# A change to a kernel

A Trainium2 kernel in Tile. Each change is traced through the code before it is run; then its result is given, and at the end why.

## The inputs

From the reference program:

~~~python
D_MODEL = 2048
BATCH = 1
SEQ = 512
DEPTH = 1
CHUNK = 64
N_META = 16
HEAD_DIM = 128
D_ATTN = D_MODEL // 2
ATTN_HEADS = D_ATTN // HEAD_DIM
POOL_WINDOWS = (2, 4, 8, 16)
N_POOL_GROUPS = len(POOL_WINDOWS)
D_POOL = D_MODEL // 2
POOL_GROUP_DIM = D_POOL // N_POOL_GROUPS
D_FF = 11 * D_MODEL // 4
CONV_WIDTH = 3
Q_BLOCK = 128
EPS = 1e-6
SPLIT_SIZES = (D_ATTN, D_ATTN, D_ATTN, ATTN_HEADS, D_POOL, D_MODEL, D_MODEL)
SPLIT_IDX = tuple(int(i) for i in np.cumsum(SPLIT_SIZES)[:-1])
D_IN = sum(SPLIT_SIZES)
F_OFF = 3 * D_ATTN
kernel_name = 'hybrid_fox_pool_convffn'
_drawn_inputs = setup_inputs
def setup_inputs(seed: int = 0) -> dict:
    key = jax.random.key(seed)
    ks = jax.random.split(key, 18)
    f32 = jnp.float32
    nrm = lambda k, shape, s: jax.random.normal(k, shape, f32) * s
    gain = lambda k, n: jnp.ones((DEPTH, n), f32) + nrm(k, (DEPTH, n), 0.02)
    b_in = nrm(ks[4], (DEPTH, D_IN), 0.02)
    f_bias = jax.random.uniform(ks[5], (DEPTH, ATTN_HEADS), f32, 1.0, 5.0)
    b_in = b_in.at[:, F_OFF:F_OFF + ATTN_HEADS].add(f_bias)
    return {
        'x': nrm(ks[0], (BATCH, SEQ, D_MODEL), 1.0),
        'meta_tokens': nrm(ks[1], (N_META, D_MODEL), 1.0),
        'mix_pre_g': gain(ks[2], D_MODEL),
        'w_in': nrm(ks[3], (DEPTH, D_MODEL, D_IN), D_MODEL ** -0.5),
        'b_in': b_in,
        'w_attn_o': nrm(ks[6], (DEPTH, D_ATTN, D_MODEL), D_ATTN ** -0.5),
        'pool_w': nrm(ks[7], (DEPTH, N_POOL_GROUPS, POOL_GROUP_DIM, POOL_GROUP_DIM), POOL_GROUP_DIM ** -0.5),
        'pool_scale': jnp.ones((DEPTH, D_POOL), f32) + nrm(ks[8], (DEPTH, D_POOL), 0.1),
        'w_pool_o': nrm(ks[9], (DEPTH, D_POOL, D_MODEL), D_POOL ** -0.5),
        'w_out': nrm(ks[10], (DEPTH, D_MODEL, D_MODEL), D_MODEL ** -0.5),
        'mix_post_g': gain(ks[11], D_MODEL),
        'ffn_pre_g': gain(ks[12], D_MODEL),
        'w_ffn_up': nrm(ks[13], (DEPTH, D_MODEL, 2 * D_FF), D_MODEL ** -0.5),
        'ffn_conv_w': nrm(ks[14], (DEPTH, CONV_WIDTH, 2 * D_FF), CONV_WIDTH ** -0.5),
        'ffn_conv_b': nrm(ks[15], (DEPTH, 2 * D_FF), 0.02),
        'w_ffn_down': nrm(ks[16], (DEPTH, D_FF, D_MODEL), D_FF ** -0.5),
        'ffn_post_g': gain(ks[17], D_MODEL),
    }
def setup_inputs(seed=0):
    import zlib
    import numpy as np
    out = dict(_drawn_inputs(seed))
    spreads = {}
    factors = {'mix_pre_g': 2.981,
     'mix_post_g': 3.519,
     'ffn_pre_g': 3.493,
     'ffn_conv_b': 3.475,
     'ffn_post_g': 4.884}
    for name, (base, spread) in spreads.items():
        noise = np.random.default_rng([zlib.crc32(name.encode()), seed]).standard_normal(out[name].shape)
        drawn = base * np.exp(spread * noise) if base else spread * noise
        out[name] = __import__('jax').numpy.asarray(drawn.astype(out[name].dtype))
    for name, factor in factors.items():
        out[name] = (out[name] * factor).astype(out[name].dtype)
    return out
~~~

## The kernel

This version passes the check below.

~~~python
from contextlib import ExitStack
import concourse.bass as bass
import concourse.tile as tile
from concourse import mybir
from concourse._compat import with_exitstack
F32 = mybir.dt.float32
F32R = mybir.dt.float32r
AF = mybir.ActivationFunctionType
OP = mybir.AluOpType
AX = mybir.AxisListType
PSUM = bass.MemoryType.PSUM
DRAM = bass.MemoryType.DRAM
RAW, HI, LO = 5, 4, 4
P = 128
D = 2048
KT = D // P
META = 16
SEQ = 512
L = META + SEQ
T0 = META - 2
NT = L - T0
NA = 258
NB = 256
HB = T0 + NA
H = 8
DFF = 5632
FT = DFF // P
GRP = 4
NG = FT // GRP
EPS = 1e-6
NEG = -1e30
SCALE = P ** -0.5
C_BIN = 0
C_G = [64, 80, 96, 112]
C_W = 128
C_B = C_W + 3 * 88
C_PS = C_B + 88
C_BF = C_PS + 8
C_N = C_BF + 1
def f32(ap):
    return ap.bitcast(F32)
@with_exitstack
def block(ctx, tc, xT, win, wf, wao, wpw, wpo, wout, wup, wdn, consts, out):
    nc = tc.nc
    ctx.enter_context(tc.manual_schedule())
    act, dve, pool, pe = nc.scalar, nc.vector, nc.gpsimd, nc.tensor
    cp = ctx.enter_context(tc.tile_pool(name="const", bufs=1))
    fp = ctx.enter_context(tc.tile_pool(name="act", bufs=70))
    wp = ctx.enter_context(tc.tile_pool(name="wts", bufs=2))
    sp = ctx.enter_context(tc.tile_pool(name="small", bufs=4))
    pp = ctx.enter_context(tc.tile_pool(name="psum", bufs=2, space=PSUM))
    dp = ctx.enter_context(tc.tile_pool(name="dram", bufs=1, space=DRAM))
    def F(name, dt=F32, n=L):
        return fp.tile([P, n], dt, name=name, tag="F")
    def mm_ps(name):
        return pp.tile([P, 1024], F32, name=name, tag="mm", bufs=3)
    def s_ps(name):
        return pp.tile([P, 512], F32, name=name, tag="s", bufs=2)
    cs = cp.tile([P, C_N], F32, name="cs")
    def col(i, n=1):
        return cs[:, i:i + n]
    order = []
    for h in range(H):
        order += [("in", h), ("in", 8 + h), ("in", 16 + h)]
    LAG = 4
    for i in range(16 + LAG):
        if i < 16:
            order.append(("in", 32 + i))
        if i >= LAG and (i - LAG) % 2 == 0:
            order.append(("ao", (i - LAG) // 2))
    order += [("in", 24 + j) for j in range(8)]
    LAG2 = 2
    for i in range(16 + LAG2):
        if i < 16:
            order.append(("in", 48 + i))
        if i == 0:
            order.append(("pw",))
        if i >= LAG2 and (i - LAG2) % 2 == 0:
            order.append(("po", (i - LAG2) // 2))
    order += [("out", i) for i in range(16)] * 2
    NH = 5
    ups = lambda f0, f1: [("up", s * FT + f) for f in range(f0, f1) for s in (0, 1)]
    order += ups(0, NH) * 2
    for g in range(NG):
        if g + 1 < NG:
            order += ups(max(NH, (g + 1) * GRP), (g + 2) * GRP)
        order += [("dn", g, m) for m in range(4)]
    srcs = {
        "in": lambda m: win[m], "ao": lambda c: wao[c], "pw": lambda: wpw, "po": lambda c: wpo[c],
        "out": lambda m: wout[m], "up": lambda m: wup[m], "dn": lambda g, m: wdn[g, m],
    }
    raws, ready = [], []
    at = {"load": 0, "conv": 0, "use": 0}
    NL = 2 * len(order)
    def load_next():
        n = at["load"]
        if n < NL:
            key = order[n // 2]
            raw = wp.tile([P, 1024], F32, name="wraw", tag="wraw", bufs=RAW)
            c = 1024 * (n % 2)
            nc.sync.dma_start(raw, srcs[key[0]](*key[1:])[:, c:c + 1024])
            raws.append(raw)
            at["load"] += 1
    def convert_next(copy=act.copy):
        n = at["conv"]
        if n < NL - 8:
            if n == at["load"]:
                load_next()
            raw = raws[n]
            raws[n] = None
            hi = wp.tile([P, 1024], F32R, name="whi", tag="whi", bufs=HI)
            lo = wp.tile([P, 1024], F32R, name="wlo", tag="wlo", bufs=LO)
            copy(hi, raw)
            dve.tensor_tensor(lo, raw, f32(hi), op=OP.subtract)
            ready.append((hi, lo))
            at["conv"] += 1
    def weights(*key, ahead=1):
        n = at["use"]
        assert order[n] == key, (order[n], key)
        at["use"] += 1
        while at["conv"] < min(NL - 8, 2 * n + 2 + (2 if ahead else -1)):
            convert_next()
        while at["load"] < min(NL, 2 * n + 2 + 2 * ahead + RAW):
            load_next()
        def w(t):
            if t >= 8 and ahead:
                while at["conv"] < min(NL - 8, 2 * n + 5):
                    convert_next()
            c = P * (t % 8)
            hi, lo = ready[2 * n + t // 8]
            return hi[:, c:c + P], lo[:, c:c + P]
        return w
    def last_weights(i):
        at["quarter"] = at.get("quarter", 2 * NL - 2 * 4 * 2)
        while at["quarter"] < min(2 * NL, 2 * NL - 16 + i + 5):
            q = at["quarter"]
            raw = raws[q // 2][:, 512 * (q % 2):512 * (q % 2 + 1)]
            hi, lo = F("dh", F32R, 512), F("dl", F32R, 512)
            split(raw, hi, lo)
            last_w.append((hi, lo))
            at["quarter"] += 1
            while at["load"] < min(NL, q // 2 + 1 + RAW):
                load_next()
        return last_w[i]
    last_w = []
    class Side:
        def __init__(self):
            self.gens, self.wait = [], 0.0
        def add(self, gen):
            self.gens.append(gen)
        def tick(self, us):
            if self.gens:
                self.wait -= us
            while self.gens and self.wait <= 0:
                try:
                    self.wait += next(self.gens[0])
                except StopIteration:
                    self.gens.pop(0)
        def finish(self):
            while self.gens:
                self.wait = 0.0
                self.tick(0.0)
    side = Side()
    def split(src, hi, lo):
        act.copy(hi, src)
        dve.tensor_tensor(lo, src, f32(hi), op=OP.subtract)
    def mm3(parts, nk, w, x):
        us = sum(3 * (xs.stop - xs.start) / 2330.0 for _, xs in parts)
        for k in range(nk):
            wh, wl = w(k)
            xh, xl = x(k)
            for j, (a, b) in enumerate(((wh, xh), (wh, xl), (wl, xh))):
                for po, xs in parts:
                    pe.matmul(po, a, b[:, xs], start=k == 0 and j == 0, stop=k == nk - 1 and j == 2)
            side.tick(us)
    ones = cp.tile([P, P], F32, name="ones")
    pool.memset(ones, 1.0)
    ident = cp.tile([P, P], F32, name="ident")
    pool.affine_select(ident, ones, [[1, P]], OP.is_equal, 0.0, base=0, channel_multiplier=-1)
    def rstd_from(accs, dst, n, ps=None):
        if ps is None:
            ps, c0 = s_ps("ps_rs"), 0
            parts = [(slice(0, n), slice(0, n))]
        else:
            c0, parts = 248, FULL
        for po, c in parts:
            for j, t in enumerate(accs):
                pe.matmul(ps[:, po], ones, t[:, c], start=j == 0, stop=j == len(accs) - 1)
        a, s = F("rs_a", n=n), F("rs_s", n=n)
        dve.tensor_scalar(a, ps[:, c0:c0 + n], 1.0 / D, EPS, op0=OP.mult, op1=OP.add)
        act.activation(s, a, AF.Sqrt)
        dve.reciprocal(dst, s)
        dve.tensor_tensor(s, a, dst, op=OP.mult)
        dve.scalar_tensor_tensor(s, s, -0.5, dst, op0=OP.mult, op1=OP.mult)
        dve.scalar_tensor_tensor(dst, s, 1.5, dst, op0=OP.add, op1=OP.mult)
    FULL = [(slice(248, 512), slice(0, 264)), (slice(512, 776), slice(264, 528))]
    TAIL = [(slice(254, 512), slice(T0, HB)), (slice(512, 768), slice(HB, L))]
    wfr = cp.tile([P, KT * H + KT], F32, name="wfr")
    xr = [F("xr") for _ in range(KT)]
    nc.sync.dma_start(wfr, wf)
    for k in range(KT):
        nc.sync.dma_start(xr[k], xT[k])
        if k in (1, 7, 13, 15):
            load_next()
        if k == 2:
            nc.sync.dma_start(cs, consts)
    warm = sp.tile([P, 1], F32, name="warm", bufs=1)
    dve.memset(warm, 0.0)
    act.activation(warm, warm, AF.Identity)
    wf_s2 = [wp.tile([P, 8, P], F32R, name="wf_s", tag="wlo", bufs=LO) for _ in range(2)]
    wfr3 = wfr[:, :KT * H].rearrange("p (k m) -> p k m", m=H)
    dve.memset(f32(wf_s2[0]), 0.0)
    pool.memset(f32(wf_s2[1]), 0.0)
    def split_f(t):
        src = wfr3[:, 8 * t:8 * t + 8]
        act.copy(wf_s2[t][:, :, 0:H], src)
        dve.tensor_tensor(wf_s2[t][:, :, 32:32 + H], src, f32(wf_s2[t][:, :, 0:H]), op=OP.subtract)
    xh = [F("xh", F32R) for _ in range(KT)]
    xl = [F("xl", F32R) for _ in range(KT)]
    xacc = [F("acc"), F("acc")]
    sq = {}
    def square_sum(k):
        if k >= 2:
            (pool if k % 2 else dve).tensor_tensor(xacc[k % 2], xacc[k % 2], sq.pop(k), op=OP.add)
    pf, pq = [s_ps("pf"), s_ps("pf")], mm_ps("pq")
    w_f = lambda k: wf_s2[k // 8][:, k % 8]
    w_q = None
    for k in range(KT):
        g = wfr[:, KT * H + k:KT * H + k + 1]
        if k == 0:
            split_f(0)
        act.activation(xh[k], xr[k], AF.Identity, scale=g)
        dve.scalar_tensor_tensor(xl[k], xr[k], g, f32(xh[k]), op0=OP.mult, op1=OP.subtract)
        if k == 1:
            w_q = weights("in", 0, ahead=0)
            split_f(1)
        if k < 2:
            act.activation(xacc[k], xr[k], AF.Square)
        else:
            sq[k] = F("sq")
            if k % 2:
                pool.tensor_tensor(sq[k], xr[k], xr[k], op=OP.mult)
            else:
                act.activation(sq[k], xr[k], AF.Square)
        if k >= 3:
            square_sum(k - 3)
        for j, b in enumerate((xh, xl)):
            for po, xs in zip(pf, (slice(0, 264), slice(264, L))):
                pe.matmul(po[:, :264], w_f(k), b[k][:, xs], start=k == 0 and j == 0, stop=k == KT - 1 and j == 1)
        for kk in ((), (0, 1))[k == 1] if k < 2 else (k,):
            for j, (a, b) in enumerate(((0, xh), (0, xl), (1, xh))):
                for po, xs in TAIL:
                    pe.matmul(pq[:, po], w_q(kk)[a], b[kk][:, xs], start=kk == 0 and j == 0,
                              stop=kk == KT - 1 and j == 2)
        if k == 7:
            convert_next()
    for k in range(KT - 3, KT):
        square_sum(k)
    pq = pq[:, 254:768]
    rstd = cp.tile([P, L], F32, name="rstd")
    c_dram = dp.tile([H, L], F32, name="c_dram")
    ccol = cp.tile([P, 4, H], F32, name="ccol")
    ccol2 = cp.tile([2, H], F32, name="ccol2")
    cmeta = cp.tile([2, H, META], F32, name="cmeta")
    def norm_x():
        yield 7.0
        rstd_from(xacc, rstd, L, mm_ps("ps_rs"))
    def forget():
        fx, fa, fb, fc = (F(n)[:H] for n in ("fx", "fa", "fb", "fc"))
        for e in range(2):
            c = slice(264 * e, 264 * e + 264)
            act.copy(fa[:, c], pf[e][32:32 + H, :264])
            dve.tensor_tensor(fx[:, c], fa[:, c], pf[e][:H, :264], op=OP.add)
        dve.tensor_tensor(fx, fx, rstd[:H], op=OP.mult)
        act.activation(fx, fx, AF.Identity, bias=cs[:H, C_BF:C_BF + 1])
        act.activation(fa, fx, AF.Abs)
        yield 2.0
        act.activation(fa, fa, AF.Exp, scale=-1.0)
        dve.tensor_scalar(fb, fa, 1.0, None, op0=OP.add)
        act.activation(fc, fb, AF.Ln)
        yield 2.0
        dve.tensor_scalar(fb, fb, -1.0, None, op0=OP.add)
        dve.tensor_tensor(fa, fa, fb, op=OP.subtract)
        dve.tensor_tensor(fc, fc, fa, op=OP.add)
        dve.scalar_tensor_tensor(fx, fx, 0.0, fc, op0=OP.min, op1=OP.subtract)
        yield 2.0
        cur, nxt = fx, fa
        sh = 1
        while sh < L:
            dve.tensor_copy(nxt[:, :sh], cur[:, :sh])
            dve.tensor_tensor(nxt[:, sh:], cur[:, sh:], cur[:, :L - sh], op=OP.add)
            cur, nxt = nxt, (fb if nxt is fa else fa)
            sh *= 2
            yield 2.0
        nc.gpsimd.dma_start(c_dram, cur)
        nc.gpsimd.dma_start(cmeta, c_dram[:, :META].unsqueeze(0).to_broadcast([2, H, META]))
        yield 12.0
        pc = s_ps("pc")
        for i in range(4):
            pe.transpose(pc[:, 8 * i:8 * i + 8], cur[:, META + P * i:META + P * (i + 1)], ident[:H, :H])
        dve.tensor_copy(ccol, pc[:, :32].rearrange("p (i h) -> p i h", h=H))
        pc2 = s_ps("pc2")
        pe.transpose(pc2[:2, :H], cur[:, T0:META], ident[:H, :H])
        dve.tensor_copy(ccol2, pc2[:2, :H])
    def proj(name, w, full):
        ps = mm_ps(name)
        parts = FULL if full else TAIL
        mm3([(ps[:, po], xs) for po, xs in parts], KT, w, lambda k: (xh[k], xl[k]))
        return ps[:, 248:776] if full else ps[:, 254:768]
    vmeta = cp.tile([P, H, META], F32, name="vmeta")
    ah, al = [None] * H, [None] * H
    s2 = cp.tile([2, H, META], F32, name="s2")
    def qkv(h):
        r = {}
        def evac(nm, base, full, ps):
            cols = slice(0, L) if full else slice(T0, L)
            b = col(C_BIN + base + h)
            t = F("t_" + nm)
            dve.tensor_tensor(t[:, cols], ps, rstd[:, cols], op=OP.mult)
            if nm == "v":
                act.activation(t, t, AF.Identity, bias=b)
                r["v"] = t
                dve.tensor_copy(vmeta[:, h, :], t[:, :META])
            else:
                hi, lo = F(nm + "h", F32R), F(nm + "l", F32R)
                act.activation(hi[:, cols], t[:, cols], AF.Identity, bias=b)
                dve.scalar_tensor_tensor(lo[:, cols], t[:, cols], b, f32(hi[:, cols]), op0=OP.add, op1=OP.subtract)
                r[nm] = (hi, lo)
        todo = []
        for nm, base, full in (("q", 0, False), ("k", 8, True), ("v", 16, True)):
            if h == 0 and nm == "q":
                todo.append((nm, base, full, pq))
                continue
            todo.append((nm, base, full, proj("p" + nm, weights("in", base + h), full)))
            if h == 0 and nm == "k":
                side.finish()
                side.add(forget())
            for e in todo:
                evac(*e)
            todo = []
        return r
    def crow_load(h):
        crow = F("crow")
        nc.gpsimd.dma_start(crow, c_dram[h:h + 1, :].to_broadcast([P, L]))
        return crow
    def normalise(s, st, nk):
        dve.reciprocal(st[:, 3:4], st[:, 2:3])
        dve.tensor_scalar(s[:, :nk], s[:, :nk], st[:, 3:4], None, op0=OP.mult)
    def attention(h, r):
        crow = crow_load(h)
        yield 3.0
        qh, ql = r["q"]
        kh, kl = r["k"]
        vT = r["v"]
        vh, vl = F("vh", F32R, SEQ), F("vl", F32R, SEQ)
        vmh = sp.tile([META, P], F32R, name="vmh", bufs=2)
        vml = sp.tile([META, P], F32R, name="vml", bufs=2)
        pv = s_ps("pv")
        for j in range(4):
            pe.transpose(pv[:, P * j:P * (j + 1)], vT[:, META + P * j:META + P * (j + 1)], ident)
        split(pv, vh, vl)
        pvm = s_ps("pvm")
        pe.transpose(pvm[:META, :P], vT[:, :META], ident)
        split(pvm[:META, :P], vmh, vml)
        yield 2.0
        p2 = s_ps("p2")
        for j, (a, b) in enumerate(((qh, kh), (qh, kl), (ql, kh))):
            pe.matmul(p2[:, :256], a[:, T0:T0 + P], b[:, :256], start=j == 0, stop=j == 2)
        dve.tensor_copy(s2[:, h, :], p2[:2, :META])
        yield 1.5
        probs = [None] * 4
        for i in (3, 2, 1, 0):
            q0 = META + P * i
            nk = q0 + P
            dd = F("dd")
            act.activation(dd[:, :nk], crow[:, :nk], AF.Identity, scale=-1.0, bias=ccol[:, i, h:h + 1])
            pool.affine_select(dd[:, q0:nk], dd[:, q0:nk], [[-1, P]], OP.is_ge, NEG, base=0, channel_multiplier=1)
            if i < 3:
                ps = s_ps("ps")
                parts = [(ps[:, :max(nk, 256)], slice(0, max(nk, 256)))]
                pss = ps[:, :nk]
            else:
                ps = mm_ps("ps3")
                parts = [(ps[:, po], xs) for po, xs in FULL]
                pss = ps[:, 248:776]
            for j, (a, b) in enumerate(((qh, kh), (qh, kl), (ql, kh))):
                for po, xs in parts:
                    pe.matmul(po, a[:, q0:nk], b[:, xs], start=j == 0, stop=j == 2)
            s = F("s")
            dve.scalar_tensor_tensor(s[:, :nk], pss, SCALE, dd[:, :nk], op0=OP.mult, op1=OP.add)
            st = sp.tile([P, 4], F32, name="st", bufs=6)
            dve.reduce_max(st[:, 0:1], s[:, :nk], axis=AX.X)
            dve.tensor_scalar(st[:, 1:2], st[:, 0:1], -1.0, None, op0=OP.mult)
            act.activation(s[:, :nk], s[:, :nk], AF.Exp, bias=st[:, 1:2], accum_out=st[:, 2:3])
            probs[i] = (s, st, nk)
            yield 2.6
            if i < 3:
                normalise(*probs[i + 1])
        normalise(*probs[0])
        yield 2.5
        pth, ptl = [None] * 4, [None] * 4
        for j in (3, 2, 1, 0):
            pt = (s_ps if j % 2 else mm_ps)("pt")
            for i in range(j, 4):
                pe.transpose(pt[:, P * i:P * (i + 1)], probs[i][0][:, META + P * j:META + P * (j + 1)], ident)
            hi, lo = F("pth", F32R, SEQ), F("ptl", F32R, SEQ)
            if j == 3:
                pool.memset(f32(hi[:, 256:384]), 0.0)
                pool.memset(f32(lo[:, 256:384]), 0.0)
            split(pt[:, P * j:512], hi[:, P * j:], lo[:, P * j:])
            pth[j], ptl[j] = hi, lo
            yield 1.4
        pm = s_ps("pm")
        for i in range(4):
            pe.transpose(pm[:META, P * i:P * (i + 1)], probs[i][0][:, :META], ident)
        mh, ml = F("pth", F32R, SEQ), F("ptl", F32R, SEQ)
        split(pm[:META], mh[:META], ml[:META])
        yield 3.0
        pa = s_ps("pa")
        steps = [(vmh, vml, mh[:META], ml[:META], 0)]
        for j in range(4):
            c = slice(P * j, P * (j + 1))
            steps.append((vh[:, c], vl[:, c], pth[j], ptl[j], min(P * j, 256)))
        for n, (a, b, c, d, q0) in enumerate(steps):
            for j, (u, w) in enumerate(((a, c), (a, d), (b, c))):
                pe.matmul(pa[:, q0:], u, w[:, q0:], start=n == 0 and j == 0, stop=n == 4 and j == 2)
        ah[h], al[h] = F("ah", F32R), F("al", F32R)
        split(pa, ah[h][:, META:], al[h][:, META:])
        yield 0
    def meta_queries():
        d2 = cp.tile([2, H, META], F32, name="d2")
        dve.tensor_tensor(d2, ccol2.unsqueeze(2).to_broadcast([2, H, META]), cmeta, op=OP.subtract)
        dve.scalar_tensor_tensor(s2, s2, SCALE, d2, op0=OP.mult, op1=OP.add)
        pool.affine_select(s2, s2, [[0, H], [-1, META]], OP.is_ge, NEG, base=T0, channel_multiplier=1)
        m2 = cp.tile([2, H], F32, name="m2")
        z2 = cp.tile([2, H], F32, name="z2")
        dve.reduce_max(m2, s2, axis=AX.X)
        dve.tensor_tensor(s2, s2, m2.unsqueeze(2).to_broadcast([2, H, META]), op=OP.subtract)
        act.activation(s2, s2, AF.Exp)
        dve.reduce_sum(z2, s2, axis=AX.X)
        dve.reciprocal(z2, z2)
        dve.tensor_tensor(s2, s2, z2.unsqueeze(2).to_broadcast([2, H, META]), op=OP.mult)
        mask = cp.tile([P, H, 2], F32, name="mask")
        m1 = cp.tile([P, H, 2], F32, name="m1")
        on = ones[:, :16].rearrange("p (h q) -> p h q", q=2)
        pool.affine_select(m1, on, [[-META, H], [0, 2]], OP.is_ge, 0.0, base=0, channel_multiplier=1)
        pool.affine_select(mask, m1, [[META, H], [0, 2]], OP.is_ge, 0.0, base=META - 1, channel_multiplier=-1)
        yield 4.0
        pt = s_ps("pt2")
        pe.transpose(pt[:, :2], s2.rearrange("q h k -> q (h k)"), ident[:2, :2])
        bd = cp.tile([P, H, 2], F32, name="bd")
        dve.tensor_tensor(bd, pt[:, :2].unsqueeze(1).to_broadcast([P, H, 2]), mask, op=OP.mult)
        vm = cp.tile([P, P], F32, name="vm")
        pvm = s_ps("pvm2")
        pe.transpose(pvm[:, :P], vmeta.rearrange("p h k -> p (h k)"), ident)
        dve.tensor_copy(vm, pvm[:, :P])
        yield 4.0
        pa = s_ps("pa2")
        pe.matmul(pa[:, :16], vm, bd.rearrange("p h q -> p (h q)"), start=True, stop=True)
        for h in range(H):
            split(pa[:, 2 * h:2 * h + 2], ah[h][:, T0:META], al[h][:, T0:META])
        yield 0
    def last_attention(h, r):
        yield from attention(h, r)
        yield from meta_queries()
    side.add(norm_x())
    for h in range(H):
        r = qkv(h)
        side.add(attention(h, r) if h < H - 1 else last_attention(h, r))
    def gate(name, m):
        return gate_act(proj(name, weights("in", m), False), m)
    def gate_act(ps, m):
        t = F("gt")
        dve.tensor_tensor(t[:, T0:], ps, rstd[:, T0:], op=OP.mult)
        act.activation(t[:, T0:], t[:, T0:], AF.Sigmoid, bias=col(C_BIN + m))
        return t
    def half_proj(name, w, i, xs_h, xs_l):
        ps = mm_ps(name)
        mm3([(ps[:, po], xs) for po, xs in TAIL], 8, lambda k: w(8 * (i % 2) + k), lambda k: (xs_h[k], xs_l[k]))
        return ps[:, 254:768]
    mp, sig = [], {}
    for i in range(16 + LAG):
        if i < 16:
            sig[i] = gate("pga", 32 + i)
        if i >= LAG:
            j = i - LAG
            if j == 0:
                side.finish()
            if j % 2 == 0:
                w = weights("ao", j // 2)
            ps = half_proj("pao", w, j, ah, al)
            m = sig.pop(j)
            dve.tensor_tensor(m[:, T0:], m[:, T0:], ps, op=OP.mult)
            mp.append(m)
    yh, yl = [], []
    dh, dl = {}, {}
    def pool_out(g, w):
        for a in range(2):
            ps = mm_ps("py")
            mm3([(ps[:, po], xs) for po, xs in TAIL], 2, lambda k: w(4 * g + 2 * a + k),
                lambda k: (dh[2 * g + k], dl[2 * g + k]))
            s = col(C_PS + 2 * g + a)
            hi, lo = F("yh", F32R), F("yl", F32R)
            act.activation(hi[:, T0:], ps[:, 254:768], AF.Identity, scale=s)
            dve.scalar_tensor_tensor(lo[:, T0:], ps[:, 254:768], s, f32(hi[:, T0:]), op0=OP.mult, op1=OP.subtract)
            yh.append(hi)
            yl.append(lo)
    for j in range(8):
        ps = proj("pu", weights("in", 24 + j), True)
        u, d = F("u"), F("d")
        win_ = 2 << (j // 2)
        dve.tensor_tensor(u, ps, rstd, op=OP.mult)
        act.activation(u, u, AF.Identity, bias=col(C_BIN + 24 + j))
        a, sh, v = u, 1, 0
        while sh < win_:
            b = F("us")
            if win_ < 16:
                v += sh
                dve.tensor_tensor(b[:, v:], a[:, v:], a[:, v - sh:L - sh], op=OP.add)
            else:
                dve.tensor_copy(b[:, :sh], a[:, :sh])
                dve.tensor_tensor(b[:, sh:], a[:, sh:], a[:, :L - sh], op=OP.add)
            a, sh = b, sh * 2
        dve.scalar_tensor_tensor(d[:, T0:], a[:, T0:], 1.0 / win_, u[:, T0:], op0=OP.mult, op1=OP.subtract)
        if win_ == 16:
            dve.scalar_tensor_tensor(d[:, T0:T0 + 1], a[:, T0:T0 + 1], 1.0 / (T0 + 1), u[:, T0:T0 + 1],
                                     op0=OP.mult, op1=OP.subtract)
        dh[j], dl[j] = F("dh", F32R), F("dl", F32R)
        split(d[:, T0:], dh[j][:, T0:], dl[j][:, T0:])
    HALF = [(0, NA, T0), (NA, NB, HB)]
    mh, ml = [None] * KT, [None] * KT
    def split_m(e, ks):
        o, n, c = HALF[e]
        for k in ks:
            if e == 0:
                mh[k], ml[k] = F("mh", F32R), F("ml", F32R)
            split(mp[k][:, c:c + n], mh[k][:, c:c + n], ml[k][:, c:c + n])
    for i in range(16 + LAG2):
        if i < 16:
            ps = proj("pgp", weights("in", 48 + i), False)
            if i == 0:
                w = weights("pw")
                for g in range(4):
                    pool_out(g, w)
            sig[i] = gate_act(ps, 48 + i)
        if i >= LAG2:
            j = i - LAG2
            if j % 2 == 0:
                w = weights("po", j // 2)
            ps = half_proj("ppo", w, j, yh, yl)
            t = sig.pop(j)
            dve.tensor_tensor(t[:, T0:], t[:, T0:], ps, op=OP.mult)
            dve.tensor_tensor(mp[j][:, T0:], mp[j][:, T0:], t[:, T0:], op=OP.add)
        if i >= 16:
            split_m(0, range(14) if i == 16 else (14, 15))
    def split_m_later():
        for k in range(KT):
            yield 1.0
            split_m(1, [k])
    side.add(split_m_later())
    r_dram = dp.tile([KT, P, SEQ], F32, name="r_dram")
    hb = [[], []]
    rs2 = rstd[:, T0:]
    def mixer_out(e):
        o, n, c = HALF[e]
        mix = []
        acc = F("acc2")
        for i in range(KT):
            w = weights("out", i)
            ps = s_ps("pw")
            mm3([(ps[:, :n], slice(c, c + n))], KT, w, lambda k: (mh[k], ml[k]))
            t = F("mix", n=NA)
            act.copy(t[:, :n], ps[:, :n])
            mix.append(t)
            if i == 0:
                act.activation(acc[:, :n], ps[:, :n], AF.Square)
            else:
                sq = F("sq2", n=NA)
                act.activation(sq[:, :n], ps[:, :n], AF.Square)
                dve.tensor_tensor(acc[:, :n], acc[:, :n], sq[:, :n], op=OP.add)
        return mix, acc
    def mixer_norm(e, mix, acc, pace):
        o, n, c = HALF[e]
        yield 4.0
        rs1, acc2 = F("rs1", n=NA), F("acc3", n=NA)
        xs = [None] * (KT + 3)
        def x_load(i):
            if i < KT:
                xs[i] = F("x2", n=NA)
                nc.sync.dma_start(xs[i][:, :n], xT[i][:, c:c + n])
        for i in range(3):
            x_load(i)
        rstd_from([acc], rs1[:, :n], n)
        rows = []
        for i in range(KT + 2):
            yield pace
            if i < KT:
                t = mix[i]
                dve.scalar_tensor_tensor(t[:, :n], t[:, :n], col(C_G[1] + i), rs1[:, :n], op0=OP.mult, op1=OP.mult)
            if i >= 2:
                p, hl, g, sq = rows[i - 2]
                dve.scalar_tensor_tensor(hl[:, NA:NA + n], p[:, :n], g, f32(hl[:, :n]), op0=OP.mult, op1=OP.subtract)
                if i > 2:
                    pool.tensor_tensor(acc2[:, :n], acc2[:, :n], sq[:, :n], op=OP.add)
                rows[i - 2] = None
            if i < KT:
                pool.tensor_tensor(t[:, :n], t[:, :n], xs[i][:, :n], op=OP.add)
                xs[i] = None
                x_load(i + 3)
                rows.append((t, F("h2", F32R, 516), col(C_G[2] + i), F("sq3", n=NA) if i else acc2))
                s = max(c, META)
                nc.sync.dma_start(r_dram[i][:, s - META:c + n - META], t[:, s - c:n])
            if 1 <= i <= KT:
                p, hl, g, sq = rows[i - 1]
                act.activation(hl[:, :n], p[:, :n], AF.Identity, scale=g)
                act.activation(sq[:, :n], p[:, :n], AF.Square)
                hb[e].append(hl)
        yield 3.0
        rstd_from([acc2], rs2[:, o:o + n], n)
    st = mixer_out(0)
    side.finish()
    side.add(mixer_norm(0, *st, 4.3))
    st = mixer_out(1)
    side.finish()
    side.add(mixer_norm(1, *st, 2.1))
    yacc = [None] * KT
    def combine(zg, zv, f, acts):
        v, g = F("cv", n=SEQ), F("cv", n=SEQ)
        ms = ((zg, g, f), (zv, v, FT + f))
        for z, a, m in ms:
            act.activation(a, z[:, 2:NT], AF.Identity, scale=col(C_W + 2 * 88 + m), bias=col(C_B + m))
        yield 1.5
        for z, a, m in ms:
            dve.scalar_tensor_tensor(a, z[:, 1:NT - 1], col(C_W + 88 + m), a, op0=OP.mult, op1=OP.add)
        for z, a, m in ms:
            dve.scalar_tensor_tensor(a, z[:, 0:SEQ], col(C_W + m), a, op0=OP.mult, op1=OP.add)
        act.activation(g, g, AF.Gelu_apprx_tanh)
        yield 2.0
        dve.tensor_tensor(g, g, v, op=OP.mult)
        yield 0.7
        hi, lo = F("fh", F32R, SEQ), F("fl", F32R, SEQ)
        split(g, hi, lo)
        acts.append((hi, lo))
        yield 0.1
    def up_half(e, m, z):
        o, n, c = HALF[e]
        w = weights("up", m)
        ps = s_ps("pu0")
        mm3([(ps[:, :n], slice(0, n))], KT, w,
            lambda k: (hb[e][k][:, :n], hb[e][k][:, NA:NA + n]))
        dve.tensor_tensor(z[:, o:o + n], ps[:, :n], rs2[:, o:o + n], op=OP.mult)
    def up_full(m):
        w = weights("up", m)
        ps = mm_ps("pup")
        for k in range(KT):
            wh, wl = w(k)
            for j in range(3):
                a = (wh, wh, wl)[j]
                b = (0, NA, 0)[j]
                for e, (o, n, c) in enumerate(HALF):
                    pe.matmul(ps[:, 254 + o:254 + o + n], a, hb[e][k][:, b:b + n],
                              start=k == 0 and j == 0, stop=k == KT - 1 and j == 2)
            side.tick(3 * NT / 2330.0)
        z = F("z")
        dve.tensor_tensor(z[:, :NT], ps[:, 254:768], rs2, op=OP.mult)
        return z
    acts = [[] for _ in range(NG)]
    def up_group(g):
        for f in range(max(NH, g * GRP), (g + 1) * GRP):
            zg, zv = up_full(f), up_full(FT + f)
            side.add(combine(zg, zv, f, acts[g]))
    zs = {}
    for e in range(2):
        if e == 1:
            side.finish()
        for f in range(NH):
            for m in (f, FT + f):
                if e == 0:
                    zs[m] = F("z")
                up_half(e, m, zs[m])
            if e == 1:
                side.add(combine(zs.pop(f), zs.pop(FT + f), f, acts[f // GRP]))
    def down(g, m4, xs, c0, n, sink):
        w = weights("dn", g, m4)
        for a in range(4):
            ps = s_ps("pd") if a % 2 else mm_ps("pdm")
            mm3([(ps[:, :n], slice(c0, c0 + n))], GRP, lambda k: w(4 * a + k), lambda k: xs[k])
            sink(4 * m4 + a, ps[:, :n])
    def accumulate(i, ps):
        if yacc[i] is None:
            yacc[i] = F("yacc", n=SEQ)
            act.copy(yacc[i], ps)
        else:
            dve.tensor_tensor(yacc[i], yacc[i], ps, op=OP.add)
    for g in range(NG - 1):
        up_group(g + 1)
        assert len(acts[g]) == GRP
        for m4 in range(4):
            down(g, m4, acts[g], 0, SEQ, accumulate)
        acts[g] = None
    side.finish()
    def final(c0, accs, rr):
        yield 4.0
        rs3 = F("rs3", n=256)
        rstd_from(accs, rs3, 256)
        ys = [yacc[i][:, c0:c0 + 256] for i in range(KT)]
        def scale(eng, i):
            if c0:
                eng.tensor_tensor(ys[i], ys[i], rs3, op=OP.mult)
            else:
                dve.scalar_tensor_tensor(ys[i], ys[i], col(C_G[3] + i), rs3, op0=OP.mult, op1=OP.mult)
        def add_out(eng, i):
            eng.tensor_tensor(ys[i], ys[i], rr[i // 2][:, 256 * (i % 2):256 * (i % 2) + 256], op=OP.add)
            nc.sync.dma_start(out[i][:, c0:c0 + 256], ys[i])
        for i in range(0, KT - 1, 3):
            for f in (scale, add_out):
                for j, eng in enumerate((dve, dve, pool) if c0 else (dve, pool, pool)):
                    f(eng, i + j)
            yield 2.2
        for f in (scale, add_out):
            f(dve, KT - 1)
    act.activation(warm, warm, AF.Sqrt)
    wl_ = [None] * KT
    for e in range(2):
        c0 = 256 * e
        acc = F("acc4", n=256)
        accs, todo = [acc], []
        def square(i, y):
            sq = F("sq4", n=256) if i else acc
            act.activation(sq, y, AF.Square)
            if e:
                act.activation(y, y, AF.Identity, scale=col(C_G[3] + i))
            if i >= KT - 3:
                accs.append(sq)
            elif i:
                (dve if i % 2 else pool).tensor_tensor(acc, acc, sq, op=OP.add)
        for i in range(KT):
            if e == 0:
                wl_[i] = last_weights(i)
            wh, wl = wl_[i]
            ps = s_ps("pd") if i % 2 else mm_ps("pdm")
            mm3([(ps[:, :256], slice(c0, c0 + 256))], GRP,
                lambda k: (wh[:, P * k:P * (k + 1)], wl[:, P * k:P * (k + 1)]), lambda k: acts[NG - 1][k])
            y = yacc[i][:, c0:c0 + 256]
            dve.tensor_tensor(y, y, ps[:, :256], op=OP.add)
            todo.append((i, y))
            if i >= 2:
                square(*todo.pop(0))
        for t in todo:
            square(*t)
        rr = []
        for i in range(0, KT, 2):
            rr.append(F("rr", n=SEQ))
            nc.sync.dma_start(rr[-1].rearrange("p (a n) -> p a n", a=2),
                              r_dram[i:i + 2, :, c0:c0 + 256].rearrange("a p n -> p a n"))
        side.add(final(c0, accs, rr))
    side.finish()
_ORDER = ["xT", "win", "wf", "wao", "wpw", "wpo", "wout", "wup", "wdn", "consts"]
def _arrange(inputs):
    import numpy as np
    a = {k: np.asarray(v) for k, v in inputs.items()}
    r = np.concatenate([a["meta_tokens"], a["x"][0]], axis=0)
    w_in, b_in = a["w_in"][0], a["b_in"][0]
    cols = np.r_[0:3072, 3080:8200]
    def stationary(w):
        k, m = w.shape
        return w.reshape(k // P, P, m // P, P).transpose(2, 1, 0, 3)
    def pairs(w):
        s = stationary(w)
        return s.reshape(s.shape[0] // 2, 2, P, s.shape[2], P).transpose(0, 2, 1, 3, 4)
    def vec(v):
        return v.reshape(-1, P).T
    wd = a["w_ffn_down"][0].reshape(NG, GRP, P, 4, 4, P).transpose(0, 3, 2, 4, 1, 5)
    bf = np.zeros((P, 1), b_in.dtype)
    bf[:H, 0] = b_in[3072:3080]
    consts = np.concatenate(
        [vec(b_in[cols])] + [vec(a[n]) for n in ("mix_pre_g", "mix_post_g", "ffn_pre_g", "ffn_post_g")]
        + [vec(a["ffn_conv_w"][0][j]) for j in range(3)] + [vec(a["ffn_conv_b"][0]), vec(a["pool_scale"][0]), bf],
        axis=1)
    pw = np.stack([stationary(a["pool_w"][0][g]).transpose(1, 0, 2, 3) for g in range(4)])
    res = {
        "xT": r.T.reshape(KT, P, L),
        "win": stationary(w_in[:, cols]).reshape(64, P, 2048),
        "wf": np.concatenate([w_in[:, 3072:3080].reshape(KT, P, H).transpose(1, 0, 2).reshape(P, KT * H),
                              vec(a["mix_pre_g"][0])], axis=1),
        "wao": pairs(a["w_attn_o"][0]).reshape(8, P, 2048),
        "wpw": pw.transpose(1, 0, 2, 3, 4).reshape(P, 2048),
        "wpo": pairs(a["w_pool_o"][0]).reshape(8, P, 2048),
        "wout": stationary(a["w_out"][0]).reshape(KT, P, 2048),
        "wup": stationary(a["w_ffn_up"][0]).reshape(2 * FT, P, 2048),
        "wdn": wd.reshape(NG, 4, P, 2048),
        "consts": consts,
    }
    return {k: np.ascontiguousarray(v) for k, v in res.items()}
def kernel(**inputs):
    import numpy as np
    import concourse.bacc as bacc
    from concourse.bass_utils import run_bass_kernel_spmd
    arrays = _arrange(inputs)
    nc = bacc.Bacc("TRN2", target_bir_lowering=False, num_devices=1)
    args = [nc.dram_tensor(n, arrays[n].shape, F32, kind="ExternalInput").ap() for n in _ORDER]
    out = nc.dram_tensor("out", (KT, P, SEQ), F32, kind="ExternalOutput").ap()
    with tile.TileContext(nc) as tc:
        block(tc, *args, out)
    r = run_bass_kernel_spmd(nc, [arrays], core_ids=[0])
    got = r.results[0]["out"]
    return np.ascontiguousarray(got.transpose(2, 0, 1).reshape(1, SEQ, D))
~~~

## The check

Each version is built for the chip and then run in the instruction-level simulator with its race detector on. The run must end, and the outputs must be finite and agree with the reference within bounds. A version can fail by a data race, a semaphore race, a deadlock, NaN or inf, wrong values, a read of memory that it has not written, or a refusal by the build. The simulator fills memory that was never written with NaN and refuses most reads of bytes that still belong to an earlier tile. Tile gives a tile its slot at its first write; tiles of one tag take their slots in the order in which the code first writes them, while other ready work may be reordered; a deadlock over slots is found when the kernel is built. The race detector takes semaphore waits and drains, with what follows from them, as order. Queue order serves between TensorE's matmuls and transposes, except in the row-tile case below; on another engine it does not order a compute instruction's write after an earlier compute instruction's read, whatever the distance. It also counts as data races, when nothing orders them, two engines on one PSUM bank and 32-partition quadrant, reads included; two matmuls from different row tiles of one tiling mode into one bank and quadrant; and two Pool instructions in which different Q7 cores both read or both write the same 16 partitions, the cores being counted from each operand's start partition. A wait on an engine's compute instruction covers its earlier compute instructions. Most reads of SBUF or PSUM bytes last written under another tensor's name are refused, padding included.

## Change 1, to the kernel above

~~~diff
--- before.py
+++ after.py
@@ -10,7 +10,8 @@
 AX = mybir.AxisListType
 PSUM = bass.MemoryType.PSUM
 DRAM = bass.MemoryType.DRAM
-RAW, HI, LO = 5, 4, 4
+RAW, HI, LO = 6, 4, 4
+NOUT = 6
 P = 128
 D = 2048
 KT = D // P
@@ -45,7 +46,7 @@
     ctx.enter_context(tc.manual_schedule())
     act, dve, pool, pe = nc.scalar, nc.vector, nc.gpsimd, nc.tensor
     cp = ctx.enter_context(tc.tile_pool(name="const", bufs=1))
-    fp = ctx.enter_context(tc.tile_pool(name="act", bufs=70))
+    fp = ctx.enter_context(tc.tile_pool(name="act", bufs=68))
     wp = ctx.enter_context(tc.tile_pool(name="wts", bufs=2))
     sp = ctx.enter_context(tc.tile_pool(name="small", bufs=4))
     pp = ctx.enter_context(tc.tile_pool(name="psum", bufs=2, space=PSUM))
@@ -77,7 +78,9 @@
             order.append(("pw",))
         if i >= LAG2 and (i - LAG2) % 2 == 0:
             order.append(("po", (i - LAG2) // 2))
-    order += [("out", i) for i in range(16)] * 2
+    out_steps = [(i, (0,)) for i in (0, 1)] + [(i, (0, 1)) for i in range(2, NOUT)]
+    out_steps += [(i, (0,)) for i in range(NOUT, KT)] + [(i, (1,)) for i in (0, 1, *range(NOUT, KT))]
+    order += [("out", i) for i, _ in out_steps]
     NH = 5
     ups = lambda f0, f1: [("up", s * FT + f) for f in range(f0, f1) for s in (0, 1)]
     order += ups(0, NH) * 2
@@ -263,8 +266,9 @@
     ccol2 = cp.tile([2, H], F32, name="ccol2")
     cmeta = cp.tile([2, H, META], F32, name="cmeta")
     def norm_x():
-        yield 7.0
-        rstd_from(xacc, rstd, L, mm_ps("ps_rs"))
+        dve.tensor_tensor(xacc[0], xacc[0], xacc[1], op=OP.add)
+        yield 8.0
+        rstd_from(xacc[:1], rstd, L, mm_ps("ps_rs"))
     def forget():
         fx, fa, fb, fc = (F(n)[:H] for n in ("fx", "fa", "fb", "fc"))
         for e in range(2):
@@ -561,24 +565,25 @@
     r_dram = dp.tile([KT, P, SEQ], F32, name="r_dram")
     hb = [[], []]
     rs2 = rstd[:, T0:]
-    def mixer_out(e):
-        o, n, c = HALF[e]
-        mix = []
-        acc = F("acc2")
-        for i in range(KT):
-            w = weights("out", i)
-            ps = s_ps("pw")
-            mm3([(ps[:, :n], slice(c, c + n))], KT, w, lambda k: (mh[k], ml[k]))
-            t = F("mix", n=NA)
-            act.copy(t[:, :n], ps[:, :n])
-            mix.append(t)
-            if i == 0:
-                act.activation(acc[:, :n], ps[:, :n], AF.Square)
-            else:
-                sq = F("sq2", n=NA)
-                act.activation(sq[:, :n], ps[:, :n], AF.Square)
-                dve.tensor_tensor(acc[:, :n], acc[:, :n], sq[:, :n], op=OP.add)
-        return mix, acc
+    mix = [[None] * KT for _ in range(2)]
+    macc = [F("acc2"), F("acc2")]
+    def mixer_out(i, es):
+        w = weights("out", i)
+        if len(es) == 2:
+            big = mm_ps("pw2")
+            pss = [big[:, 254:512], big[:, 512:768]]
+        else:
+            pss = [s_ps("pw")[:, :HALF[es[0]][1]]]
+        mm3([(ps, slice(HALF[e][2], HALF[e][2] + HALF[e][1])) for e, ps in zip(es, pss)], KT, w,
+            lambda k: (mh[k], ml[k]))
+        for e, ps in zip(es, pss):
+            n = HALF[e][1]
+            t = mix[e][i] = F("mix", n=NA)
+            act.copy(t[:, :n], ps)
+            sq = F("sq2", n=NA) if i else macc[e]
+            act.activation(sq[:, :n], ps, AF.Square)
+            if i:
+                dve.tensor_tensor(macc[e][:, :n], macc[e][:, :n], sq[:, :n], op=OP.add)
     def mixer_norm(e, mix, acc, pace):
         o, n, c = HALF[e]
         yield 4.0
@@ -617,12 +622,13 @@
                 hb[e].append(hl)
         yield 3.0
         rstd_from([acc2], rs2[:, o:o + n], n)
-    st = mixer_out(0)
+    for n, (i, es) in enumerate(out_steps):
+        mixer_out(i, es)
+        if n == KT - 1:
+            side.finish()
+            side.add(mixer_norm(0, mix[0], macc[0], 2.7))
     side.finish()
-    side.add(mixer_norm(0, *st, 4.3))
-    st = mixer_out(1)
-    side.finish()
-    side.add(mixer_norm(1, *st, 2.1))
+    side.add(mixer_norm(1, mix[1], macc[1], 2.1))
     yacc = [None] * KT
     def combine(zg, zv, f, acts):
         v, g = F("cv", n=SEQ), F("cv", n=SEQ)
~~~

### Trace

1. The diff, hunk by hunk.
- a. `RAW` 5→6: one more `wraw` slot of [128,1024] fp32; `NOUT = 6`.
- b. `fp` bufs 70→68: tag "F".
- c. `order`: 32 "out" entries become `out_steps`.
- d. `norm_x`: a DVE add `xacc[0] += xacc[1]`, `yield 8.0`, `rstd_from(xacc[:1], ...)`.
- e. `mixer_out(i, es)`: one or both halves per weight; `mm_ps("pw2")` columns 254:768; `mix[e][i]`, `macc[e]`.
- f. The driver loop: `mixer_norm(0)` is added after step n=15 with pace 2.7; `mixer_norm(1)` after the loop.

2. Space (a, b). A `wraw` slot is 4096 B per partition. An F slot is 528×4 = 2112 B, a multiple of 32. The change is +4096 − 4224 = −128 B. The total shrinks.

3. Weight order (c). `out_steps` has 2 + 4 + 10 + 12 = 28 entries. `order` and the driver iterate the same list, so `assert order[n] == key` holds. Half 0 gets tiles 0,1 | 2..5 | 6..15, all sixteen, complete at n=15 = KT−1. Half 1 gets 2..5, then 0,1, then 6..15, also sixteen. `NL` follows `len(order)`. The load bound `2n+2+2*ahead+RAW` grows by one together with `bufs=RAW`, so the lead of loads over slots is unchanged.

4. `norm_x` (d). `side.add(norm_x())` comes after the last `square_sum`. The add is traced at the first tick, inside the k projection of h=0, when both accumulators are fully written over 528 columns. Both inputs start at partition 0. With one accumulator each part is a single matmul, start and stop both set, in banks 0 and 1. `side.finish()` after "k" runs `rstd_from` before `evac` reads `rstd`. The sum is the same.

5. Does half 1 read `mh`/`ml` columns not yet split? `split_m_later` has 16 × `yield 1.0`. Steps n=0,1 tick 16 times each at 3×258/2330 = 0.332, a total of 10.63. The first tick takes wait to −0.332, and `next` yields 1.0. Split k is traced once the cumulative ticks reach k+1. After n=1, splits k=0..9 are traced. In n=2, `us` = 3×514/2330 = 0.662. The tick follows the matmuls of k, so matmul k sees 10.63 + 0.662k and needs k+1:
- k=10: 17.2 ≥ 11.
- k=15: 20.6 ≥ 16.

Was `side` empty with zero wait at the `add`? `side.finish()` at `j == 0` of the gate loop emptied it, setting wait to 0 before each `next`. The last `next` raises StopIteration and leaves wait at 0. `tick` lowers wait only when `gens` is non-empty. Every split precedes its reader in trace order.

6. PSUM in `pw2`. `big[:, 254:512]` is 258 columns in bank 0 and `big[:, 512:768]` is 256 columns in bank 1. The rhs slices are 14:272 and 272:528. Each group has its own bank, so the `start` flags do not clear each other's bits, which is the hazard that the Trainium skill's "PSUM — Partial Sum Buffer" describes for a shared bank. Only ScalarE reads these, after all matmuls of the step.

7. Who first writes `macc[e]`? The code is `sq = F("sq2") if i else macc[e]`, then `if i: dve.tensor_tensor(macc[e], macc[e], sq, add)`.
- e=0: n=0 has i=0, so `act.activation(macc[0][:, :258], ps, Square)` initialises it. Later tiles add. This is correct.
- e=1: the first step containing half 1 is n=2, `(2, (0, 1))`. Here i=2, so `sq` is a fresh tile, and DVE executes `macc[1][:, :256] = macc[1][:, :256] + sq`. No earlier line writes `macc[1]`: `macc = [F("acc2"), F("acc2")]` only declares it. The initialising write for e=1 comes at n=16, `(0, (1,))`.

So at n=2 the add reads a tile that has never been written. That same instruction is the tile's first write, so the slot is assigned there from the "F" pool. By this point hundreds of F tiles have cycled through 68 slots, so columns 0:256 hold bytes last written under another tile's name. The check refuses such a read. This happens on every schedule.

8. Consequence beyond the read. At n=16 the Square overwrites `macc[1]`, discarding both the garbage and the squares of tiles 2..5. The half-1 norm would cover 12 of 16 tiles, so `rs1` would be too large by about √(16/12) ≈ 1.15. A NaN would thus be erased and finite wrong values would follow, but only if the run got past step 7.

9. Could an earlier build failure come first: a deadlock over 68 F slots? Live tiles in the mixer phase:
- n=0: `mh`/`ml` 32, `mp` 16 until their half-1 split, `macc[0]`, a few `mix`: about 52.
- n=15: 32 + `mix[0]` 16 + `mix[1]` 4 + `macc` 2 + `sq2` 1 = 55.
- n=16..27: `mixer_norm(0)` adds `rs1`, `acc3`, 3–4 `x2`, about 2 `sq3`, and one `h2` per row while releasing `mix[0]` rows two trips later. Each step ticks 16×0.33 = 5.27, 63 in total, against 4 + 18×2.7 + 3 = 55.6.
- At the end: 32 + 16 `h2` + 16 `mix[1]` + about 3 = 67. The old end was the same: 32 + 16 + 16 + a few.
- Near n=25 (cumulative 52, last rows): 32 + `h2` 16 + `mix[0]` 1–2 + `mix[1]` 14 + `macc[1]` + `acc3` + `sq` 1–2 ≈ 66–68.

This is tight but not shown to exceed 68.

10. The earlier phases also lose two slots. In the "pgp" loop: `xh`/`xl` 32 + `mp` 16 + `yh`/`yl` 16 + `sig` up to 3 = 67. At i=0, `dh`/`dl` 16 are released in fours while `yh`/`yl` arrive in fours: 32 + 16 + 16 + 4 = 68. In the pooling loop at j=7: 32 + 16 + 14 + `u`, two `us`, `d`, then `dh`/`dl` = about 66–67. In the down phase: 32 `h2` + 16 `yacc` + 8 + 8 `acts` + `z`/`cv` about 4 = 68, with `combine` lagging. These counts reach the limit without clearly passing it, so a build-time deadlock is possible, not certain.

11. `mixer_norm(0, mix[0], macc[0], 2.7)` is added with all sixteen `mix[0]` entries set. It writes `rs2[:, :258]` after all gate reads of `rstd`. `mixer_norm(1)` gets a full `mix[1]` indexed by i, matching `C_G[1] + i`.

12. Weighing. A slot deadlock would show at build, but the counts give it only as a possibility at 67–68 of 68. The read of `macc[1]` at n=2 is certain and precedes the wrong norm of step 8. The forecast is a refused read of bytes that belong to an earlier tile, at the DVE add into `macc[1]`.

Verdict before the run: it reads memory that it has not written, or goes out of bounds (chance of passing: 3 in 100).

### Result

The version read memory that it had not written, or went out of bounds.

~~~text
RuntimeError: Attempt to read data for sbuf tensor acc2_11017 (id: 1017) accessed memory that's potentially conflicting with
  - dd_1168 (line 55, id: 165)
  - yh_8263 (line 55, id: 816)
~~~

## Trying a fix

Step 7 found it: acc2_11017 is macc[1], read by the DVE add at weight tile 2 before any Square wrote it; dd_1168 and yh_8263 are earlier tiles on those bytes. Initialising on each half's first visit also cures step 8's reset at tile 0.

~~~diff
--- before.py
+++ after.py
@@ -567,5 +567,5 @@
     rs2 = rstd[:, T0:]
     mix = [[None] * KT for _ in range(2)]
-    macc = [F("acc2"), F("acc2")]
+    macc = [None, None]
     def mixer_out(i, es):
         w = weights("out", i)
@@ -581,7 +581,10 @@
             t = mix[e][i] = F("mix", n=NA)
             act.copy(t[:, :n], ps)
-            sq = F("sq2", n=NA) if i else macc[e]
+            first = macc[e] is None
+            sq = F("acc2") if first else F("sq2", n=NA)
             act.activation(sq[:, :n], ps, AF.Square)
-            if i:
+            if first:
+                macc[e] = sq
+            else:
                 dve.tensor_tensor(macc[e][:, :n], macc[e][:, :n], sq[:, :n], op=OP.add)
     def mixer_norm(e, mix, acc, pace):
~~~

Each half's first Square now creates and fills its accumulator, and its other fifteen squares are added. The failing version got through the build with 68 F slots. The patch removes one sq2 at step n=2 and adds a brief one at n=16, before the norm of half 0 fills its rows, so the late peak is unchanged. What remains is a later fault hidden by the stopped run, which is unlikely. Chance of passing: 93 in 100.

The patched version passed the check.

The run confirms the repair under the simulator; the patched version was not run on a chip. The initialising write now precedes the adds in both halves, so it cures the fault. It adds no extra wait and gives up no part of the change. With one `sq2` fewer at n=2 and one more at n=16, 68 "F" slots still build. The `norm_x`, `RAW` and pace hunks passed only together with the rest. No printed line shows another place to mend.

## Why change 1 failed

The check refuses most reads of bytes last written under another tile's name, this DVE add's included, so an accumulator must be written before it is first read. The earlier `for i in range(KT)` met i=0 first in each half, which made the test on `i` valid. By the code a chip would be harmed too: the overwrite at tile 0 erases the stale bytes but leaves half 1's norm wrong.

The trace in hindsight. Step 7 decided it. Step 8's second fault follows from the code; no run showed it alone, and it is absent from the patched version.

Step 5 is false in "`side.finish()` at `j == 0` of the gate loop emptied it". `last_attention` yields 28 + 8 = 36, and the five gate projections before that call tick 5 × 16 × 0.662 = 52.9. The ticks emptied the queue, leaving `wait` between −0.66 and 0, not necessarily 0. The splits only come earlier, so the conclusion holds.

Step 4 is false in the same way in "`side.finish()` after "k" runs `rstd_from`". The k projection of h=0 ticks 16 × 0.680 = 10.9 against `yield 8.0`, so a tick inside it traces `rstd_from`, and `side.finish()` finds the queue empty. `rstd` is still written before `evac` reads it, so that conclusion holds too.

Steps 9 and 10 rested on estimated live counts. The failing version got past the build and the patched version passed, which settles that neither has a slot deadlock at 68.

To carry over. When a change reorders or merges the loop that feeds an accumulator, list the order in which each accumulator is visited. Check that an initialising write comes before its first add, and that none comes after an add. Here the test on `i` decided between the two.
